# A change to a kernel

A Trainium2 kernel in Tile. Each change is traced through the code before it is run; then its result is given, and at the end why.

## The inputs

From the reference program:

~~~python
D_MODEL = 1024
BATCH = 1
SEQ = 512
DEPTH = 2
N_MIXERS = 2
CHUNK = 64
RMS_EPS = 1e-6
RWKV_HEAD = 64
RWKV_HEADS = D_MODEL // RWKV_HEAD
DECAY_LORA = max(32, int(round(1.8 * D_MODEL ** 0.5 / 32)) * 32)
A_LORA = max(32, int(round(1.8 * D_MODEL ** 0.5 / 32)) * 32)
GATE_LORA = max(32, int(round(0.6 * D_MODEL ** 0.8 / 32)) * 32)
GN_EPS = 64e-5
N_SHIFT_MIX = 6
SGU_BLOCK = 128
D_SGU = D_MODEL
SGU_GROUPS = 8
SGU_GROUP_DIM = D_SGU // SGU_GROUPS
LN_EPS = 1e-5
D_FF = -(-8 * D_MODEL // (3 * 256)) * 256
N_A = (DEPTH + 1) // N_MIXERS + (0 if N_MIXERS == 2 else 0)
N_B = DEPTH // N_MIXERS
kernel_name = "rwkv7_sgu_interleaved_sandwich_trunk"
_drawn_inputs = setup_inputs
def setup_inputs(seed: int = 0) -> dict:
    key = jax.random.key(seed)
    ks = jax.random.split(key, 32)
    D = D_MODEL
    nrm = lambda k, shape, scale: jax.random.normal(k, shape, jnp.float32) * scale
    return {
        "x": nrm(ks[0], (BATCH, SEQ, D), 1.0),
        "norm_gains": 1.0 + nrm(ks[1], (DEPTH, 4, D), 0.1),
        "rwkv_mix": jax.random.uniform(ks[2], (N_A, N_SHIFT_MIX, D), jnp.float32),
        "rwkv_w_rkv": nrm(ks[3], (N_A, 3, D, D), D ** -0.5),
        "rwkv_w0": jax.random.uniform(ks[4], (N_A, D), jnp.float32, -6.5, -1.5),
        "rwkv_w1": nrm(ks[5], (N_A, D, DECAY_LORA), D ** -0.5),
        "rwkv_w2": nrm(ks[6], (N_A, DECAY_LORA, D), 0.5 * DECAY_LORA ** -0.5),
        "rwkv_a0": nrm(ks[7], (N_A, D), 0.1),
        "rwkv_a1": nrm(ks[8], (N_A, D, A_LORA), D ** -0.5),
        "rwkv_a2": nrm(ks[9], (N_A, A_LORA, D), 0.5 * A_LORA ** -0.5),
        "rwkv_g1": nrm(ks[10], (N_A, D, GATE_LORA), D ** -0.5),
        "rwkv_g2": nrm(ks[11], (N_A, GATE_LORA, D), GATE_LORA ** -0.5),
        "rwkv_k_k": 0.85 + nrm(ks[12], (N_A, D), 0.05),
        "rwkv_k_a": 1.0 + nrm(ks[13], (N_A, D), 0.05),
        "rwkv_r_k": -0.04 + nrm(ks[14], (N_A, RWKV_HEADS, RWKV_HEAD), 0.02),
        "rwkv_gn_w": 1.0 + nrm(ks[15], (N_A, D), 0.1),
        "rwkv_gn_b": nrm(ks[16], (N_A, D), 0.02),
        "rwkv_w_o": nrm(ks[17], (N_A, D, D), D ** -0.5),
        "sgu_w_in": nrm(ks[18], (N_B, D, 2 * D_SGU), D ** -0.5),
        "sgu_b_in": nrm(ks[19], (N_B, 2 * D_SGU), 0.02),
        "sgu_ln_w": 1.0 + nrm(ks[20], (N_B, D_SGU), 0.1),
        "sgu_ln_b": nrm(ks[21], (N_B, D_SGU), 0.02),
        "sgu_ws": nrm(ks[22], (N_B, SGU_GROUPS, SGU_BLOCK, SGU_BLOCK), SGU_BLOCK ** -0.5),
        "sgu_bs": 1.0 + nrm(ks[23], (N_B, SGU_GROUPS, SGU_BLOCK), 0.1),
        "sgu_w_out": nrm(ks[24], (N_B, D_SGU, D), D_SGU ** -0.5),
        "ffn_w_gate": nrm(ks[25], (DEPTH, D, D_FF), D ** -0.5),
        "ffn_w_up": nrm(ks[26], (DEPTH, D, D_FF), D ** -0.5),
        "ffn_w_down": nrm(ks[27], (DEPTH, D_FF, D), D_FF ** -0.5),
    }
def setup_inputs(seed=0):
    import zlib
    import numpy as np
    out = dict(_drawn_inputs(seed))
    spreads = {}
    factors = {'rwkv_w1': 3.001,
     'rwkv_w2': 2.974,
     'rwkv_gn_b': 2.967,
     'sgu_b_in': 4.129,
     'sgu_ln_b': 7.808}
    for name, (base, spread) in spreads.items():
        noise = np.random.default_rng([zlib.crc32(name.encode()), seed]).standard_normal(out[name].shape)
        drawn = base * np.exp(spread * noise) if base else spread * noise
        out[name] = __import__('jax').numpy.asarray(drawn.astype(out[name].dtype))
    for name, factor in factors.items():
        out[name] = (out[name] * factor).astype(out[name].dtype)
    return out
~~~

## The kernel

This version passes the check below. Parts that the changes do not touch are left out, as marked.

~~~python
from contextlib import ExitStack
import concourse.bass as bass
import concourse.tile as tile
from concourse import mybir
from concourse.masks import make_identity
F32 = mybir.dt.float32
F32R = mybir.dt.float32r
I32 = mybir.dt.int32
AF = mybir.ActivationFunctionType
ALU = mybir.AluOpType
P = 128
T = 512
D = 1024
KT = D // P
TT = T // P
H2 = 8
C = 64
NC = T // C
DFF = 2816
NJ = DFF // P
RMS_EPS = 1e-6
# ... lines 22 to 30 stand in the diff
    def __init__(self, ctx, tc, ins, out):
        self.ctx, self.tc, self.nc = ctx, tc, tc.nc
        self.i = ins
        self.out = out
        nc = tc.nc
        ep = ctx.enter_context
        self.const = ep(tc.tile_pool(name="const", bufs=1))
        self.wp = ep(tc.tile_pool(name="wp", bufs=2))
        self.xp = ep(tc.tile_pool(name="xp", bufs=TT))
        self.f0p = ep(tc.tile_pool(name="f0p", bufs=2))
        self.gp = ep(tc.tile_pool(name="gp", bufs=2))
        self.sm = ep(tc.tile_pool(name="sm", bufs=4))
# ... lines 43 to 45 left out
        self.ps = ep(tc.tile_pool(name="ps", bufs=1, space=bass.MemoryType.PSUM))
# ... lines 47 to 49 left out
    def bank(self, tag, name):
        use = self.tags[tag]
        n = self.turn.get(use, 0)
        self.turn[use] = n + 1
        return self.ps.tile([P, 512], F32, name=name, tag=f"b{use[n % len(use)]}", bufs=1)
    def pa(self, name="pa"):
        return self.bank("pa", name)
    def pb(self, name="pb"):
        return self.bank("pb", name)
    def accs(self, half):
        return [self.bank("h1" if half else "h0", "acc") for _ in range(TT)]
    def slot(self, shape, dt, name, tag="s"):
        if tag == "x":
            return self.sx.tile(shape, dt, name=name, tag="x", bufs=XSLOTS)
        return self.sp.tile(shape, dt, name=name, tag="s", bufs=SLOTS)
    def split(self, hi, lo, src):
        self.nc.scalar.copy(hi, src)
        self.nc.vector.tensor_tensor(lo, src, hi.bitcast(F32), op=ALU.subtract)
    def weight(self, src, pool=False):
        nc = self.nc
        shape = [P] + list(src.shape[1:])
        raw = self.wp.tile(shape, F32, name="wraw", tag="wraw", bufs=2)
        nc.sync.dma_start(out=raw, in_=src)
        self.nw += 1
        wp = self.wx if self.wx and self.nw % 2 else self.wp
        hi = wp.tile(shape, F32R, name="whi", tag="whi", bufs=2)
        lo = wp.tile(shape, F32R, name="wlo", tag="wlo", bufs=2)
        if pool:
            nc.scalar.copy(hi, raw)
            nc.gpsimd.tensor_tensor(lo, raw, hi.bitcast(F32), op=ALU.subtract)
        else:
            self.split(hi, lo, raw)
        return hi, lo
    def mm3(self, out, lhs, rhs, start, stop):
        mm = self.nc.tensor.matmul
        mm(out, lhs[0], rhs[0], start=start, stop=False)
        mm(out, lhs[0], rhs[1], start=False, stop=False)
        mm(out, lhs[1], rhs[0], start=False, stop=stop)
    def rsqrt(self, ss, n, scale, eps):
        nc, sm = self.nc, self.sm
# ... lines 90 to 97 left out
        for _ in range(3):
# ... lines 99 to 102 left out
    def bcast_row(self, row):
        t = self.gp.tile([P, D], F32, name="gain", tag="gain", bufs=2)
        self.nc.gpsimd.dma_start(out=t, in_=row.partition_broadcast(P))
        return t
    def small(self, name):
        return self.sm.tile([P, 1], F32, name=name, tag=name, bufs=6 if name in ("rc", "rh") else 4)
# ... lines 109 to 128 left out
    def rows_T(self, xt, sums, bank):
# ... lines 130 to 133 left out
        for q in range(2):
            pt = bank("ptr")
# ... lines 136 to 140 left out
    def prenorm(self, col):
        hT = []
        def step(tt, xt, sums):
# ... lines 144 to 146 left out
            for kt, src in self.rows_T(xt, sums, lambda n: self.bank("tr", n)):
                g = self.vec[col][:, kt:kt + 1]
                hi, lo = hT[kt][:, 0, tok], hT[kt][:, 1, tok]
# ... lines 150 to 153 left out
        for tt in range(TT):
            junk = self.sm.tile([P, D], F32, name="hn", tag="hn", bufs=2)
            step(tt, xts[tt], [self.sumsq(xts[tt][:, c:c + 512], junk[:, c:c + 512]) for c in (0, 512)])
    def out_proj(self, acts, wrows, nk, row, xts, store=None, tail=6, step=None):
        nc = self.nc
        v = nc.vector
        gain = self.bcast_row(row)
        f0, part = [], []
        nu = nk // 2
        for half in range(2):
            cols = slice(half * 512, half * 512 + 512)
            acc = self.accs(half)
            def mms(k, tt, w):
                tok = slice(tt * P, (tt + 1) * P)
                hi, lo = acts(k)
                self.mm3(acc[tt], (hi[:, tok], lo[:, tok]), w, k == 0, k == nk - 1)
            def unit(u):
                hi, lo = self.weight(wrows(u)[:, :, cols])
                return [(hi[:, j, :], lo[:, j, :]) for j in range(2)]
            late = tail // 2 if half else 0
# ... lines 174 to 183 left out
            for tt in range(TT):
                hn = self.sm.tile([P, D], F32, name="hn", tag="hn", bufs=2)
                lo, hi = hn[:, 0:512], hn[:, 512:1024]
# ... lines 187 to 189 left out
                        ft = self.f0p.tile([P, 2, 512], F32, name="f0", tag="f0", bufs=2)
# ... lines 191 to 233 left out
    def load_features(self):
# ... lines 235 to 243 left out
        rows = self.sm.tile([P, D], F32, name="frows", tag="hn", bufs=2)[:, 0:P]
        self.vec, at = {}, 0
        vecT = self.const.tile([P, P], F32, name="vecT")
        for n, src, cnt in names:
            nc.sync.dma_start(out=rows[at:at + cnt, :], in_=src)
            self.vec[n] = vecT[:, at:at + cnt]
            at += cnt
        pt = self.pa("vt")
        nc.tensor.transpose(pt[:, 0:P], rows, self.ident)
        nc.vector.tensor_copy(vecT, pt[:, 0:P])
    def rwkv(self, nxt):
        nc, i, tc = self.nc, self.i, self.tc
        v, a, g = nc.vector, nc.scalar, nc.gpsimd
        mm = nc.tensor.matmul
        with ExitStack() as ctx:
            ep = ctx.enter_context
# ... lines 260 to 282 stand in the diff
                for j, op in ((0, ALU.is_gt), (1, ALU.is_ge)):
                    g.affine_select(out=mk2[r:r + 64, j, :], in_=mk2[r:r + 64, j, :], compare_op=op,
                                    fill=0.0, base=0, pattern=[[1, C]], channel_multiplier=-1)
            rmask = rp.tile([P, NC, C], mybir.dt.bfloat16, name="rmask")
            g.memset(rmask, 1.0)
            g.memset(rmask[:, :, 0:1], 0.0)
            bones = rp.tile([P, P], F32, name="bones")
            g.memset(bones, 0.0)
            g.memset(bones[0:64, 0:64], 1.0)
            g.memset(bones[64:128, 64:128], 1.0)
            halfb = rp.tile([P, 2, KT], F32, name="halfb")
            v.tensor_scalar(halfb[:, 0, :], self.vec["rwkv_w0"], 0.5, None, op0=ALU.mult)
            v.tensor_scalar(halfb[:, 1, :], self.vec["rwkv_a0"], -0.5, None, op0=ALU.mult)
            hka = rp.tile([P, 2, KT], F32, name="hka")
# ... lines 297 to 302 left out
            hsel = rp.tile([P, 2], F32, name="hsel")
# ... lines 304 to 322 left out
            def to_h(tt, xt, sums):
                for kt, src in self.rows_T(xt, sums, lambda n: self.bank("pl", n)):
                    dst = h[kt // 2][:, kt % 2, 1 + tt * P:1 + (tt + 1) * P]
# ... lines 326 to 337 left out
            omixv = lambda c, kt: omix[:, c * KT + kt:c * KT + kt + 1]
            def mixed(c, kt):
                t = e("xs")
                a.activation(t, hk(kt), AF.Copy, scale=omixv(c, kt))
                v.scalar_tensor_tensor(t, hs(kt), mixv(c, kt), t, op0=ALU.mult, op1=ALU.add)
                return t
            def mixed_split(c, nx):
                r = []
                for kt in range(KT):
                    t = mixed(c, kt)
                    if kt < nx:
                        s = xslot("xsx", [P, 2, T], F32R)
                    else:
                        s = s4("xsp", [P, 2, T], F32R)
                    self.split(s[:, 0, :], s[:, 1, :], t)
# ... lines 353 to 358 stand in the diff
                v.tensor_tensor(t, w1, mv.broadcast_to([P, KT, 2, 64]), op=ALU.mult)
            acc = self.bank("pt", "lora")
            for j, src in enumerate((hk, hs)):
                for kt in range(KT):
                    mm(acc, w1m[j][:, kt].rearrange("p j n -> p (j n)"), src(kt), start=j == 0 and kt == 0,
                       stop=j == 1 and kt == KT - 1)
            hf = el("hf")
            a.activation(hf[0:64], acc[0:64], AF.Tanh)
            v.tensor_copy(hf[64:128], acc[64:128])
            hid = rp.tile([P, 2, T], F32R, name="hid")
# ... lines 369 to 383 stand in the diff
                g1h, g1l = self.weight(i["rwkv_g1"][0].rearrange("(kt p) n -> p kt n", p=P)[:, :, 0:P])
                g1b = e2("g1b", (P, KT, 32))
                nc.sync.dma_start(out=g1b, in_=i["rwkv_g1"][0].rearrange("(kt p) n -> p kt n", p=P)[:, :, P:160])
                g1s = e2("g1s", (P, KT, 64), F32R)
                self.split(g1s[:, :, 0:32], g1s[:, :, 32:64], g1b)
                accA, accB = self.pb("gA"), self.pb("gB")
                for kt in range(KT):
                    xg = mixed(5, kt)
                    xgs = s4("xgs", [P, 2, T], F32R)
                    self.split(xgs[:, 0, :], xgs[:, 1, :], xg)
                    self.mm3(accA, (g1h[:, kt, :], g1l[:, kt, :]), (xgs[:, 0, :], xgs[:, 1, :]), kt == 0, kt == KT - 1)
                    if kt:
                        mm(accB[0:32], g1s[:, kt, 0:32], xgs[:, 1, :], start=False, stop=False)
                    mm(accB[0:64], g1s[:, kt, :], xgs[:, 0, :], start=kt == 0, stop=kt == KT - 1)
                    if kt == 0:
                        mm(accB[0:32], g1s[:, kt, 0:32], xgs[:, 1, :], start=False, stop=False)
                sgf = e("sgf")
                a.activation(sgf, accA, AF.Tanh, scale=0.5)
                v.tensor_scalar(sgf, sgf, 0.5, 0.5, op0=ALU.mult, op1=ALU.add)
                self.split(sg[:, 0, :], sg[:, 1, :], sgf)
                sb = e("sgbf")
                a.copy(sb[0:32], accB[32:64])
                v.tensor_tensor(sb[0:32], sb[0:32], accB[0:32], op=ALU.add)
                a.activation(sb[0:32], sb[0:32], AF.Tanh, scale=0.5)
                v.tensor_scalar(sb[0:32], sb[0:32], 0.5, 0.5, op0=ALU.mult, op1=ALU.add)
# ... lines 409 to 416 stand in the diff
                        hi, lo = self.weight(wrkv[2].rearrange("(u j p) n -> u p j n", p=P, j=4)[u][:, :, cols])
                        for j in range(4):
                            kt = 4 * u + j
                            for tt in range(TT):
                                tok = slice(tt * P, (tt + 1) * P)
                                self.mm3(acc[tt // 2][:, (tt % 2) * 256:(tt % 2) * 256 + 256],
                                         (xs[kt][:, 0, tok], xs[kt][:, 1, tok]), (hi[:, j, :], lo[:, j, :]),
                                         kt == 0 and tt % 2 == 0, kt == KT - 1 and tt % 2 == 1)
                    for n in range(2):
                        t = e("vev")
                        a.copy(t, acc[n])
                        nc.sync.dma_start(out=Vd.rearrange("(n j p) f -> n p j f", p=P, j=2)[n][:, :, cols],
                                          in_=t.rearrange("p (j f) -> p j f", j=2))
            fv = lambda n, p: self.vec[n][:, p:p + 1]
            def small_split(name, src_fn, b):
                raw = rp.tile([P, 2 * P], F32, name=name, tag="ss_raw", bufs=1)
                src_fn(raw, slice(b * 2 * P, (b + 1) * 2 * P))
                hi = rp.tile([P, 2 * P], F32R, name=name + "h", tag="ss_hi", bufs=2)
                lo = rp.tile([P, 2 * P], F32R, name=name + "l", tag="ss_lo", bufs=2)
                self.split(hi, lo, raw)
                return hi, lo
            def load_wa2(raw, cs):
                nc.sync.dma_start(out=raw[0:64], in_=i["rwkv_w2"][0][:, cs])
# ... lines 440 to 462 stand in the diff
                cum = e2("cum")
                for q in q2:
                    v.tensor_tensor_scan(cum[:, q], rmask.rearrange("p c t -> p (c t)"), tw[:, q], 0.0, op0=ALU.mult, op1=ALU.add)
                Pp = e2("Pp", (P, 2, NC, C + 1))
                Ppf = Pp.rearrange("p q c t -> p (q c) t")
                g.memset(Ppf[:, :, 0:1], 1.0)
                a.activation(Ppf[:, :, 1:C + 1], flat(cum).rearrange("p (c t) -> p c t", t=C), AF.Exp, scale=-DECAY)
                Pi = cum
                a.activation(flat(Pi), flat(cum), AF.Exp, scale=DECAY, bias=lnh[:, 0:1])
                v.tensor_copy(pc, Pp[:, :, :, C])
                kp = e2("kp")
                for q in q2:
                    v.tensor_scalar(kp[:, q, :], ta[:, q, :], hka[:, 0, pr(q):pr(q) + 1], hka[:, 1, pr(q):pr(q) + 1],
                                    op0=ALU.mult, op1=ALU.add)
                g.tensor_tensor(flat(kp), flat(kp), flat(k), op=ALU.mult)
# ... lines 478 to 484 stand in the diff
                a.activation(flat(ri), flat(ri), AF.Exp, scale=-0.5)
# ... lines 486 to 556 stand in the diff
                g.tensor_tensor(LAs, LAs, m16.unsqueeze(1).unsqueeze(3).broadcast_to([P, 16, 4, 16]), op=ALU.mult)
                LXd, Dmd = diag(LX), diag(Dm)
                for j in range(15):
                    n = 15 - j
                    tm = rp.tile([P, 2, 64], F32, name="tm", tag="tm", bufs=1)
                    tv = tm[:, :, 0:n * (j + 1)].rearrange("p b (i c) -> p b i c", c=j + 1)
# ... lines 563 to 579 stand in the diff
                quarters = [(64 * hd + 32 * x, hd, x) for hd in q2 for x in q2]
                Qp = self.bank("pt", "Qp")
                for u in range(16):
                    for z, hd, x in quarters:
                        mm(Qp[z:z + 32, u * 32:(u + 1) * 32], LAu[z:z + 32, u, 32 * x:32 * x + 32], Dn[z:z + 32, u, x, :],
                           start=True, stop=True)
                Qs = el("Qs", (P, 16, 32))
                v.tensor_tensor(Qs, Qp.rearrange("p (u s) -> p u s", s=32), id32.unsqueeze(1).broadcast_to([P, 16, 32]), op=ALU.add)
                Np = self.bank("pt", "Np")
                Tp = self.bank("pt", "Tp")
                for u in range(16):
                    for z, hd, x in quarters:
                        if x == 0:
                            mm(Np[z:z + 32, u * 32:(u + 1) * 32], Dt[z:z + 32, u, x, :], Qs[z:z + 32, u, :], start=True, stop=True)
# ... lines 594 to 602 left out
                Q2p = self.bank("pt", "Q2p")
                for u in range(16):
                    for z in (0, 64):
                        mm(Q2p[z + 32:z + 64, u * 32:(u + 1) * 32], LAu[z:z + 32, u, 32:64], Dn2[z:z + 32, u, :],
                           start=True, stop=True)
                Q2 = el("Q2", (P, 16, 32))
                a.copy(Q2[32:64].rearrange("p u s -> p (u s)"), Q2p[32:64, :])
                v.tensor_copy(Q2[96:128].rearrange("p u s -> p (u s)"), Q2p[96:128, :])
                T2p = self.bank("pt", "T2p")
                for u in range(16):
                    for hd in q2:
                        z = 64 * hd
                        mm(T2p[z:z + 32, u * 32:(u + 1) * 32], Q2[z + 32:z + 64, u, :], bdT[z + 32:z + 64, u, hd, 32:64],
                           start=True, stop=True)
                for hd, cp in ((0, a.copy), (1, v.tensor_copy)):
# ... lines 618 to 624 stand in the diff
                    a.copy(mt.rearrange("p c f -> p (c f)"), mp)
                    for hd in range(2):
                        rows, other = head[hd], head[1 - hd]
                        gh = self.bank("pt", "gh")
# ... lines 629 to 641 stand in the diff
                    for hd in range(2):
                        nc.sync.dma_start(out=su[64 * (1 - hd):64 * (1 - hd) + 64, :, hd, :], in_=vv[:, :, hd, :])
                        if c == 0:
                            g.memset(su[64 * hd:64 * hd + 64, :, hd, :], 0.0)
                    return su
                su = new_su(0)
                for c in range(NC):
                    hh, cc = c // 4, c % 4
# ... lines 650 to 672 stand in the diff
                        su = nsu
                return Y
            def group_norm(b, o, Y, tts):
                n, n4 = len(tts), 4 * len(tts)
                ts = slice(tts[0], tts[-1] + 1)
                last = b == 3
                m = v if last else g
                fs = slice(b * 2 * P, (b + 1) * 2 * P)
                y4 = Y[:, ts].rearrange("p t q (h v) -> p (t q h) v", h=2)
                yf = Y[:, ts].rearrange("p t q f -> p t (q f)")
                mu = self.sm.tile([P, n4], F32, name="mu", tag="mu", bufs=2)
                v.tensor_reduce(mu, y4, axis=mybir.AxisListType.X, op=ALU.add)
                v.tensor_scalar(mu, mu, 1.0 / 64, None, op0=ALU.mult)
                v.tensor_tensor(y4, y4, mu.unsqueeze(2).broadcast_to([P, n4, C]), op=ALU.subtract)
                sq = self.sm.tile([P, n4, C], F32, name="hn", tag="hn", bufs=2)
# ... lines 688 to 695 left out
                for q in range(2):
                    g.tensor_tensor(Vn[:, :, q], Vn[:, :, q],
                                    o["BN"][:, ts, q].unsqueeze(3).broadcast_to([P, n, 2, C]), op=ALU.mult)
                gw = self.gnw[:, fs].unsqueeze(1).broadcast_to([P, n, 2 * P])
                gb = self.gnb[:, fs].unsqueeze(1).broadcast_to([P, n, 2 * P])
                vf = Vn.rearrange("p t q h v -> p t (q h v)")
                g.tensor_tensor(vf, vf, gb, op=ALU.add)
                m.tensor_tensor(yf, yf, gw, op=ALU.mult)
                v.tensor_tensor(yf, yf, vf, op=ALU.add)
            def finish(b, o, Y):
                for tts in ((0, 1), (2, 3)) if b == 3 else ((0, 1, 2, 3),):
                    group_norm(b, o, Y, tts)
                fs = slice(b * 2 * P, (b + 1) * 2 * P)
                gh, gl = small_split("g2", load_g2, b)
                raw = rp.tile([96, 2 * P], F32, name="g2r", tag="ss_raw", bufs=1)
                for r in (0, 32, 64):
                    nc.sync.dma_start(out=raw[r:r + 32], in_=i["rwkv_g2"][0][P:160, fs])
# ... lines 713 to 763 stand in the diff
                nc.sync.dma_start(out=xts[t], in_=i["x"][0, t * P:(t + 1) * P, :])
            wo = i["rwkv_w_o"][0].rearrange("(u j p) n -> u p j n", p=P, j=2)
            hT, step = self.prenorm("g02") if nxt else (None, None)
            self.out_proj(acts, lambda u: wo[u], KT, i["norm_gains"][0, 1], xts, tail=4, step=step)
            return xts, hT
    def sgu(self, xts, hT, step):
        nc, i = self.nc, self.i
        v, a, g = nc.vector, nc.scalar, nc.gpsimd
        mm = nc.tensor.matmul
# ... lines 773 to 777 left out
        for q in range(2):
            pt = self.pa("wst")
# ... lines 780 to 785 left out
        for half in range(2):
            cols = slice(D + half * 512, D + half * 512 + 512)
            hc = slice(half * 512, half * 512 + 512)
            acc = self.accs(half)
            for u in range(4):
                hi, lo = self.weight(w_in.rearrange("(u j p) n -> u p j n", p=P, j=2)[u][:, :, cols], pool=half == 0)
# ... lines 792 to 803 left out
        for tt in range(TT):
# ... lines 805 to 814 left out
        for m in range(KT):
            hi, lo = self.weight(w_in.rearrange("(kt p) n -> p kt n", p=P)[:, :, m * P:(m + 1) * P])
            acc = self.pa("u")
# ... lines 818 to 822 left out
        for m in range(8):
            acc = self.pa("s")
# ... lines 825 to 835 left out
def build(tc, ins, out, only=None):
    with ExitStack() as ctx:
# ... lines 838 to 847 left out
        if only != "rwkv":
            k.tags = BANKS
            k.fp = ctx.enter_context(tc.tile_pool(name="fp", bufs=1))
            k.wx = ctx.enter_context(tc.tile_pool(name="wx", bufs=2))
# ... lines 852 to 891 left out
~~~

## The check

Each version is built for the chip and then run in the instruction-level simulator with its race detector on. The run must end, and the outputs must be finite and agree with the reference within bounds. A version can fail by a data race, a semaphore race, a deadlock, NaN or inf, wrong values, a read of memory that it has not written, or a refusal by the build. The simulator fills memory that was never written with NaN and refuses most reads of bytes that still belong to an earlier tile. Tile gives a tile its slot at its first write; tiles of one tag take their slots in the order in which the code first writes them, while other ready work may be reordered; a deadlock over slots is found when the kernel is built.

## Change 1, to the kernel above

~~~diff
--- before.py
+++ after.py
@@ -22,9 +22,12 @@
 GN_EPS = 64e-5
 LN_EPS = 1e-5
 LN_HALF = -0.6931471805599453
-BANKS_RWKV = dict(pa=(0,), pl=(1, 2), pt=(3, 4), pb=(5, 6), pf=(7,), h0=(0, 1, 2, 3), h1=(4, 7, 5, 6), tr=(1, 2))
+BANKS_RWKV = dict(pa=(0,), pl=(1, 2), pt=(3, 4), pb=(5, 6), pe=(0, 7, 3, 4), us=(0,), yp=(7,), mp=(5,), pf=(6,),
+                  h0=(0, 1, 2, 3), h1=(4, 7, 5, 6), tr=(1, 2))
 BANKS = dict(pa=(3, 0, 4, 7), pb=(1, 2, 5, 6), h0=(1, 2, 5, 6), h1=(3, 0, 4, 7), tr=(1, 2, 5, 6))
 SLOTS = 17
+E2 = 7
+PLAN = "P0 P1 E0 P2 E1 P3 E2 E3 X0 F0 V0 V1 F1 B0 V2 V3 S0 F2 B1 N0 S1 F3 B2 N1 S2 B3 N2 S3 N3".split()
 XSLOTS = 13
 DECAY = 0.5 * 0.6065306597126334
 class Trunk:
@@ -260,23 +263,19 @@
             rp = ep(tc.tile_pool(name="rp", bufs=1))
             dp = ep(tc.tile_pool(name="dp", bufs=1, space=bass.MemoryType.DRAM))
             Vd = dp.tile([T, D], F32, name="Vd")
-            kd = dp.tile([KT, P, T], F32, name="kd")
-            rd = dp.tile([KT, P, T], F32, name="rd")
+            sa = [dp.tile([2, P, 2, T], F32, name="sa") for _ in range(4)]
+            sb = [dp.tile([P, 2, NC, 2, C], F32, name="sb") for _ in range(4)]
             od = dp.tile([KT, P, T], F32, name="od")
             def e(name, shape=(P, T), dt=F32):
                 return rp.tile(list(shape), dt, name=name, tag="e", bufs=2)
             def el(name, shape=(P, T), dt=F32):
                 return rp.tile(list(shape), dt, name=name, tag="el", bufs=2)
             def e2(name, shape=(P, 2, T), dt=F32):
-                return rp.tile(list(shape), dt, name=name, tag="e2", bufs=7)
+                return rp.tile(list(shape), dt, name=name, tag="e2", bufs=E2)
             def s4(name, shape, dt=F32):
                 return self.slot(shape, dt, name)
             def xslot(name, shape, dt=F32):
                 return self.xp.tile(shape, dt, name=name, tag="x", bufs=TT)
-            def wslot(name, shape, tag):
-                return self.wp.tile(shape, F32, name=name, tag=tag, bufs=2)
-            def gslot(name, shape):
-                return self.gp.tile(shape, F32, name=name, tag="gain", bufs=2)
             mk2 = rp.tile([P, 2, C], F32, name="mk2")
             g.memset(mk2, 1.0)
             for r in (0, 64):
@@ -353,6 +352,9 @@
                     r.append(s)
                 return r
             wrkv = i["rwkv_w_rkv"][0]
+            q2 = range(2)
+            units = [(hh, q) for hh in range(2) for q in q2]
+            head = [slice(0, 64), slice(64, 128)]
             w1m = [s4("w1m", [P, KT, 2, 64]) for _ in range(2)]
             for t, m in ((w1m[0], omix), (w1m[1], self.vec["mix"])):
                 mv = m[:, 3 * KT:5 * KT].rearrange("p (j k) -> p k j", j=2).unsqueeze(3)
@@ -369,15 +371,18 @@
             self.split(hid[:, 0, :], hid[:, 1, :], hf)
             def feat_proj(w, xs, p):
                 acc = self.bank("pl", "proj")
-                hi, lo = self.weight(w.rearrange("(kt p) n -> p kt n", p=P)[:, :, p * P:(p + 1) * P], pool=p % 2 == 1)
+                hi, lo = self.weight(w.rearrange("(kt p) n -> p kt n", p=P)[:, :, p * P:(p + 1) * P], pool=True)
                 for kt in range(KT):
                     self.mm3(acc, (hi[:, kt, :], lo[:, kt, :]), (xs[kt][:, 0, :], xs[kt][:, 1, :]), kt == 0, kt == KT - 1)
                 return acc
-            def kr_proj(w, xs, dst, ps):
-                for p in ps:
-                    t = e("ev")
-                    a.copy(t, feat_proj(w, xs, p))
-                    nc.sync.dma_start(out=dst[p], in_=t)
+            def kr_proj(b):
+                o = []
+                for w, xs, n in ((wrkv[1], xk, "k"), (wrkv[0], xr, "r")):
+                    t = e2(n)
+                    for q in q2:
+                        a.copy(t[:, q, :], feat_proj(w, xs, 2 * b + q))
+                    o.append(t)
+                return o
             sg = rp.tile([P, 2, T], F32R, name="sg")
             sgb = rp.tile([96, T], F32R, name="sgb")
             def g_hidden():
@@ -409,8 +414,8 @@
                 a.copy(sgb[0:32], sb[0:32])
                 a.copy(sgb[32:64], sb[0:32])
                 v.tensor_tensor(sgb[64:96], sb[0:32], sgb[0:32].bitcast(F32), op=ALU.subtract)
-            def v_proj(xs):
-                for qt in range(4):
+            def v_proj(xs, qts):
+                for qt in qts:
                     cols = slice(qt * 256, qt * 256 + 256)
                     acc = [self.pb("v") for _ in range(2)]
                     for u in range(2):
@@ -440,23 +445,21 @@
                 nc.sync.dma_start(out=raw[64:128], in_=i["rwkv_a2"][0][:, cs])
             def load_g2(raw, cs):
                 nc.sync.dma_start(out=raw, in_=i["rwkv_g2"][0][0:P, cs])
-            q2 = range(2)
             flat = lambda t: t.rearrange("p q t -> p (q t)")
-            def early(b):
+            full = lambda t: t.rearrange("p b r -> p (b r)")[:, 0:1024].rearrange("p (t s) -> p t s", s=32)
+            diag = lambda t: t[:, :, 0:512].rearrange("p b (t s) -> p b t s", s=32)
+            def early(b, k, r):
                 wh, wl = small_split("wa2", load_wa2, b)
-                pc = self.sm.tile([P, 2, NC], F32, name="pc", tag="pc", bufs=3)
+                pc = rp.tile([P, 2, NC], F32, name="pc", tag="pc", bufs=4)
                 pr = lambda q: 2 * b + q
                 fcs = lambda q: slice(q * P, (q + 1) * P)
-                k, r = e2("k"), e2("r")
-                nc.sync.dma_start(out=k, in_=kd[2 * b:2 * b + 2].rearrange("q p t -> p q t"))
-                nc.sync.dma_start(out=r, in_=rd[2 * b:2 * b + 2].rearrange("q p t -> p q t"))
                 tw, ta = e2("tw"), e2("ta")
                 for q in q2:
-                    acc = self.pa("w")
+                    acc = self.bank("pe", "w")
                     self.mm3(acc, (wh[0:64, fcs(q)], wl[0:64, fcs(q)]), (hid[0:64, 0, :], hid[0:64, 1, :]), True, True)
                     a.activation(tw[:, q, :], acc, AF.Tanh, scale=0.5, bias=halfb[:, 0, pr(q):pr(q) + 1])
                 for q in q2:
-                    acc = self.pa("a")
+                    acc = self.bank("pe", "a")
                     self.mm3(acc, (wh[64:128, fcs(q)], wl[64:128, fcs(q)]), (hid[64:128, 0, :], hid[64:128, 1, :]), True, True)
                     a.activation(ta[:, q, :], acc, AF.Tanh, scale=-0.5, bias=halfb[:, 1, pr(q):pr(q) + 1])
                 v.tensor_scalar(flat(tw), flat(tw), 1.0, None, op0=ALU.add)
@@ -478,7 +481,7 @@
                 ri = tw
                 for q in q2:
                     a.activation(ri[:, q, :], k[:, q, :], AF.Square, scale=fv("rwkv_k_k", pr(q)))
-                    ssp = self.pa("ssp")
+                    ssp = self.bank("pe", "ssp")
                     mm(ssp, bones, ri[:, q, :], start=True, stop=True)
                     v.tensor_scalar(ri[:, q, :], ssp, 1e-24, None, op0=ALU.max)
                 a.activation(flat(ri), flat(ri), AF.Ln)
@@ -486,71 +489,73 @@
                 kk = k
                 for q in q2:
                     v.scalar_tensor_tensor(kk[:, q, :], k[:, q, :], nkk[:, pr(q):pr(q) + 1], ri[:, q, :], op0=ALU.mult, op1=ALU.mult)
-                return dict(k=kk, r=r, ta=ta, kp=kp, Pp=Pp, Pi=Pi, pc=pc)
-            def late(b, o):
-                kk, r, ta, kp, Pp, Pi, pc = (o[n] for n in ("k", "r", "ta", "kp", "Pp", "Pi", "pc"))
-                pr = lambda q: 2 * b + q
-                LA = gslot("LA", [P, 2, NC, C]) if b == 0 else wslot("LA", [P, 2, NC, C], "wlo")
+                sv = lambda t: flat(t).rearrange("p (c t) -> p c t", t=C)
+                ma = ri
+                v.tensor_tensor(sv(ma), sv(kk), Ppf[:, :, 0:C], op=ALU.mult)
+                v.scalar_tensor_tensor(flat(kk), flat(ta), -1.0, flat(kk), op0=ALU.add, op1=ALU.mult)
+                v.tensor_tensor(flat(kk), flat(kk), flat(Pi), op=ALU.mult)
+                bps = self.bank("pe", "bps")
+                for q in q2:
+                    v.scalar_tensor_tensor(ta[:, q, :], r[:, q, :], fv("rwkv_r_k", pr(q)), kp[:, q, :], op0=ALU.mult, op1=ALU.mult)
+                    for c in range(NC):
+                        tt, par = c // 2, c % 2
+                        mm(bps[par * 64:par * 64 + 64, (tt * 2 + q) * 2:(tt * 2 + q) * 2 + 2], ta[:, q, c * C:(c + 1) * C],
+                           hsel, start=True, stop=True)
+                BN = rp.tile([P, TT, 2, 2], F32, name="bn", tag="bn", bufs=4)
+                v.tensor_copy(BN.rearrange("p t q h -> p (t q h)"), bps[:, 0:16])
+                g.tensor_tensor(sv(r), sv(r), Ppf[:, :, 1:C + 1], op=ALU.mult)
+                g.tensor_tensor(flat(kp), flat(kp), flat(Pi), op=ALU.mult)
+                nc.sync.dma_start(out=sa[b][0], in_=ma)
+                nc.sync.dma_start(out=sa[b][1], in_=r)
+                for hd in range(2):
+                    for n, t in ((hd, kk), (1 - hd, kp)):
+                        nc.sync.dma_start(out=sb[b][head[hd], :, :, n, :].rearrange("p q c t -> p (q c) t"), in_=sv(t)[head[hd]])
+                return dict(pc=pc, BN=BN)
+            def front(b, o):
+                pc = o["pc"]
+                MV, ST, BX = {}, {}, {}
+                for hh in range(2):
+                    st = ST[hh] = e2("ST", (P, 2, 4, 2, C))
+                    nc.sync.dma_start(out=st.rearrange("p q c n t -> p q (c n t)"),
+                                      in_=sb[b][:, :, 4 * hh:4 * hh + 4].rearrange("p q c n t -> p q (c n t)"))
+                    for q in q2:
+                        mv = MV[hh, q] = s4("MV", [P, 2, 4, 2, C])
+                        for hd in range(2):
+                            for n in range(2):
+                                nc.sync.dma_start(out=mv[head[hd], n, :, hd],
+                                                  in_=sa[b][n, head[hd], q, 4 * hh * C:4 * hh * C + 4 * C].rearrange("p (c t) -> p c t", t=C))
+                LA = e2("LA", (P, 2, NC, C))
                 LX = self.f0p.tile([P, 2, 528], F32, name="LX", tag="f0", bufs=2)
                 Dm = self.f0p.tile([P, 2, 528], F32, name="Dm", tag="f0", bufs=2)
-                full = lambda t: t.rearrange("p b r -> p (b r)")[:, 0:1024].rearrange("p (t s) -> p t s", s=32)
-                diag = lambda t: t[:, :, 0:512].rearrange("p b (t s) -> p b t s", s=32)
                 for hd in range(2):
                     g.memset(LA[64 * hd + 32:64 * hd + 64, :, :, 0:32], 0.0)
                 g.memset(full(Dm), 0.0)
                 g.memset(Dm.rearrange("p b r -> p (b r)")[:, 0:1024:33], 1.0)
-                units = [(hh, q) for hh in range(2) for q in q2]
-                head = [slice(0, 64), slice(64, 128)]
-                ch = lambda t, rows, hh, q: t[rows, q].rearrange("p (c t) -> p c t", t=C)[:, 4 * hh:4 * hh + 4]
-                MV, ST, BX = {}, {}, {}
                 for hh, q in units:
-                    mv = MV[hh, q] = s4("MV", [P, 4, 2, 2, C])
-                    cs = slice(4 * hh, 4 * hh + 4)
-                    for hd in range(2):
-                        rows = head[hd]
-                        v.tensor_tensor(mv[rows, :, 0, hd, :], ch(kk, rows, hh, q), Pp[rows, q, cs, 0:C], op=ALU.mult)
-                        g.tensor_tensor(mv[rows, :, 1, hd, :], ch(r, rows, hh, q), Pp[rows, q, cs, 1:C + 1], op=ALU.mult)
-                v.scalar_tensor_tensor(flat(kk), flat(ta), -1.0, flat(kk), op0=ALU.add, op1=ALU.mult)
-                for hh in range(2):
-                    stt = s4("ST", [P, 2, 4, 2, C]) if b == 0 else wslot("ST", [P, 2, 4, 2, C], "whi")
-                    for q in q2:
-                        st = ST[hh, q] = stt[:, q]
-                        for hd in range(2):
-                            rows = head[hd]
-                            v.tensor_tensor(st[rows, :, hd, :], ch(kk, rows, hh, q), ch(Pi, rows, hh, q), op=ALU.mult)
-                            g.tensor_tensor(st[rows, :, 1 - hd, :], ch(kp, rows, hh, q), ch(Pi, rows, hh, q), op=ALU.mult)
-                bps = self.pa("bps")
-                for q in q2:
-                    v.scalar_tensor_tensor(r[:, q, :], r[:, q, :], fv("rwkv_r_k", pr(q)), kp[:, q, :], op0=ALU.mult, op1=ALU.mult)
-                    for c in range(NC):
-                        tt, par = c // 2, c % 2
-                        mm(bps[par * 64:par * 64 + 64, (tt * 2 + q) * 2:(tt * 2 + q) * 2 + 2], r[:, q, c * C:(c + 1) * C],
-                           hsel, start=True, stop=True)
-                BN = self.sm.tile([P, TT, 2, 2], F32, name="bn", tag="bn", bufs=3)
-                v.tensor_copy(BN.rearrange("p t q h -> p (t q h)"), bps[:, 0:16])
-                for hh, q in units:
-                    st, mv = ST[hh, q], MV[hh, q]
-                    bx = BX[hh, q] = (xslot if b == 0 and hh == 0 else s4)("BX", [P, 4, 3, C])
+                    st, mv = ST[hh][:, q], MV[hh, q]
+                    bx = BX[hh, q] = s4("BX", [P, 4, 3, C])
                     for hd in range(2):
                         rows, other = head[hd], head[1 - hd]
                         lm = self.bank("pl", "lm")
                         for cc in range(4):
-                            mm(lm[:, cc * P:(cc + 1) * P], st[rows, cc].rearrange("p a t -> p (a t)"), mv[rows, cc, :, hd, :],
-                               start=True, stop=True)
+                            mm(lm[:, cc * P:(cc + 1) * P], st[rows, cc].rearrange("p n t -> p (n t)"), mv[rows, :, cc, hd, :], start=True, stop=True)
                         lv = lm.rearrange("p (c a t) -> p c a t", c=4, a=2)
                         la = LA[:, q, 4 * hh:4 * hh + 4]
-                        v.tensor_tensor(mv[other, :, :, hd, :], lv[other], mk2[other].unsqueeze(1).broadcast_to([64, 4, 2, C]),
-                                        op=ALU.mult)
+                        v.tensor_tensor(mv[other, :, :, hd].rearrange("p a c t -> p c a t"), lv[other],
+                                        mk2[other].unsqueeze(1).broadcast_to([64, 4, 2, C]), op=ALU.mult)
                         for z, x in ((64 * hd, 0), (64 * hd + 32, 32)):
                             a.copy(la[z:z + 32, :, x:C], lv[z:z + 32, :, 0, x:C])
                         a.copy(bx[rows, :, 1, :], lv[rows, :, 1, :])
                     g.tensor_tensor(bx[:, :, 1, :], bx[:, :, 1, :], mk2[:, 1:2, :].broadcast_to([P, 4, C]), op=ALU.mult)
-                    sf = st.rearrange("p c a t -> p c (a t)")
+                    sf = st.rearrange("p c n t -> p c (n t)")
                     g.tensor_tensor(sf, sf, pc[:, q, 4 * hh:4 * hh + 4].unsqueeze(2).broadcast_to([P, 4, 2 * C]), op=ALU.mult)
                     pt = self.bank("pl", "bkt")
                     for cc in range(4):
                         nc.tensor.transpose(pt[:, cc * P:(cc + 1) * P], sf[:, cc], self.ident)
                     a.copy(bx[:, :, 0:3:2, :], pt.rearrange("p (c h f) -> p c h f", c=4, h=2))
+                o.update(MV=MV, BX=BX, LA=LA, LX=LX, Dm=Dm)
+            def back(b, o):
+                MV, BX, LA, LX, Dm = (o[n] for n in ("MV", "BX", "LA", "LX", "Dm"))
                 v.transpose(full(LX), LA.rearrange("p q c (x t) -> p t (q c x)", x=2))
                 LAu = LA.rearrange("p q c t -> p (q c) t")
                 LAs = LA.rearrange("p q c (x t) -> p (q c) x t", t=16)
@@ -563,17 +568,17 @@
                     v.tensor_tensor(tv, LXd[:, :, j + 1:16, j:j + 1].broadcast_to([P, 2, n, j + 1]),
                                     Dmd[:, :, j:j + 1, 0:j + 1].broadcast_to([P, 2, n, j + 1]), op=ALU.mult)
                     v.tensor_tensor(Dmd[:, :, j + 1:16, 0:j + 1], Dmd[:, :, j + 1:16, 0:j + 1], tv, op=ALU.add)
-                Dt = (gslot if b == 0 else xslot)("Dt", [P, 16, 2, 32])
+                Dt = e2("Dt", (P, 16, 2, 32))
                 Dn = self.sm.tile([P, 16, 2, 32], F32, name="hn", tag="hn", bufs=2)
                 v.transpose(Dn.rearrange("p u x s -> p s (u x)"), full(Dm).rearrange("p t s -> p s t"))
                 v.transpose(Dt.rearrange("p u x t -> p t (u x)"), full(Dm))
                 MVt = {}
                 for hh in range(2):
-                    mt = xslot("MVt", [P, 2, 4, P]) if b == 0 else wslot("MVt", [P, 2, 4, P], "wraw")
+                    mt = e2("MVt", (P, 2, 4, P))
                     for q in q2:
                         pt = self.bank("pl", "mvt")
                         for cc in range(4):
-                            nc.tensor.transpose(pt[:, cc * P:(cc + 1) * P], MV[hh, q][:, cc, 0].rearrange("p h t -> p (h t)"),
+                            nc.tensor.transpose(pt[:, cc * P:(cc + 1) * P], MV[hh, q][:, 0, cc].rearrange("p h t -> p (h t)"),
                                                 self.ident)
                         MVt[hh, q] = mt[:, q]
                         a.copy(mt[:, q].rearrange("p c f -> p (c f)"), pt)
@@ -618,7 +623,7 @@
                     z = 64 * hd
                     cp(bdT[z:z + 32, :, hd, 32:64], T2p[z:z + 32, :].rearrange("p (u t) -> p u t", t=32))
                 for hh, q in units:
-                    mp, mt, mv, bx = self.bank("pt", "mp"), MVt[hh, q], MV[hh, q], BX[hh, q]
+                    mp, mt, mv, bx = self.bank("mp" if b else "pt", "mp"), MVt[hh, q], MV[hh, q], BX[hh, q]
                     for cc in range(4):
                         mm(mp[:, cc * P:(cc + 1) * P], bdT[:, q * NC + 4 * hh + cc].rearrange("p h t -> p (h t)"), mt[:, cc, :],
                            start=True, stop=True)
@@ -629,13 +634,12 @@
                         for cc in range(4):
                             mm(gh[:, cc * P:(cc + 1) * P], mt[rows, cc, :], bx[rows, cc, hd:hd + 2, :], start=True, stop=True)
                         gv = gh.rearrange("p (c a t) -> p c a t", c=4, a=2)
-                        a.copy(mv[rows, :, 0, hd, :], gv[rows, :, hd])
-                        v.tensor_tensor(mv[other, :, 0, hd, :], gv[other, :, hd], bx[other, :, 2 * hd, :], op=ALU.add)
-                        v.tensor_tensor(mv[:, :, 1, hd, :], gv[:, :, 1 - hd], mv[:, :, 1, hd, :], op=ALU.add)
-                return dict(MV=MV, pc=pc, BN=BN)
+                        a.copy(mv[rows, 0, :, hd], gv[rows, :, hd])
+                        v.tensor_tensor(mv[other, 0, :, hd], gv[other, :, hd], bx[other, :, 2 * hd, :], op=ALU.add)
+                        v.tensor_tensor(mv[:, 1, :, hd], gv[:, :, 1 - hd], mv[:, 1, :, hd], op=ALU.add)
             def scan(b, o):
                 MV, pc = o["MV"], o["pc"]
-                Y = (s4 if b == 0 else xslot)("Y", [P, TT, 2, P])
+                Y = xslot("Y", [P, TT, 2, P])
                 def new_su(c):
                     su = rp.tile([P, 2, 2, C], F32, name="su", tag="su", bufs=5)
                     vv = Vd[c * C:(c + 1) * C, 2 * b * P:2 * b * P + 2 * P].rearrange("t (q h v) -> t q h v", q=2, h=2)
@@ -650,23 +654,23 @@
                     tt, par = c // 2, c % 2
                     if c < NC - 1:
                         nsu = new_su(c + 1)
-                        us = self.pb("us")
+                        us = self.bank("us", "us")
                         for q in q2:
                             for hd in range(2):
                                 rows = slice(64 * hd, 64 * hd + 64)
-                                mm(us[rows, q * C:(q + 1) * C], MV[hh, q][:, cc, 0, hd, :], su[:, q, hd, :], start=True, stop=True)
+                                mm(us[rows, q * C:(q + 1) * C], MV[hh, q][:, 0, cc, hd, :], su[:, q, hd, :], start=True, stop=True)
                         for q in q2:
                             for hd in range(2):
                                 rows = slice(64 * hd, 64 * hd + 64)
                                 v.scalar_tensor_tensor(nsu[rows, q, hd, :], su[rows, q, hd, :], pc[rows, q, c:c + 1],
                                                        us[rows, q * C:(q + 1) * C], op0=ALU.mult, op1=ALU.add)
                     if par == 0:
-                        yp = self.pb("Yp")
+                        yp = self.bank("yp", "Yp")
                     yr = slice(64 * par, 64 * par + 64)
                     for q in q2:
                         for hd in range(2):
                             yc = slice(q * P + hd * C, q * P + hd * C + C)
-                            mm(yp[yr, yc], MV[hh, q][:, cc, 1, hd, :], su[:, q, hd, :], start=True, stop=True)
+                            mm(yp[yr, yc], MV[hh, q][:, 1, cc, hd, :], su[:, q, hd, :], start=True, stop=True)
                     if par == 1:
                         a.copy(Y[:, tt].rearrange("p q f -> p (q f)"), yp[:, 0:2 * P])
                     if c < NC - 1:
@@ -713,51 +717,56 @@
                 gx = rp.tile([96, 2 * P], F32R, name="g2x", tag="g2x", bufs=1)
                 a.copy(gx, raw)
                 v.tensor_tensor(gx[32:64], raw[32:64], gx[32:64].bitcast(F32), op=ALU.subtract)
-                ob = e2("ob")
+                obs = []
                 for q in range(2):
                     fc = slice(q * P, (q + 1) * P)
                     gps = self.bank("pf", "gate")
                     self.mm3(gps, (gh[:, fc], gl[:, fc]), (sg[:, 0, :], sg[:, 1, :]), True, False)
                     mm(gps, gx[:, fc], sgb, start=False, stop=True)
-                    gT = e("gT")
-                    a.copy(gT, gps)
+                    ob = e("ob")
+                    obs.append(ob)
+                    a.copy(ob, gps)
                     yt = self.bank("pf", "yt")
                     for tt in range(TT):
                         nc.tensor.transpose(yt[:, tt * P:(tt + 1) * P], Y[:, tt, q, :], self.ident)
-                    v.tensor_tensor(ob[:, q, :], yt, gT, op=ALU.mult)
-                if b == 3:
-                    return ob
-                nc.sync.dma_start(out=od[2 * b:2 * b + 2].rearrange("q p t -> p q t"), in_=ob)
+                    v.tensor_tensor(ob, yt, ob, op=ALU.mult)
+                    if b < 3:
+                        nc.sync.dma_start(out=od[2 * b + q], in_=ob)
+                return obs
             g_hidden()
-            xs = mixed_split(1, 4)
-            kr_proj(wrkv[1], xs, kd, range(H2))
-            xs = mixed_split(0, 4)
-            kr_proj(wrkv[0], xs, rd, range(2))
-            ops = {0: early(0)}
-            kr_proj(wrkv[0], xs, rd, range(2, H2))
-            xs = mixed_split(2, 0)
-            ops[0].update(late(0, ops[0]))
-            ops[1] = early(1)
-            v_proj(xs)
-            self.gnw = self.bcast_row(i["rwkv_gn_w"][0])
-            self.gnb = self.bcast_row(i["rwkv_gn_b"][0])
-            for b in range(4):
-                Y = scan(b, ops[b])
-                if b < 3:
-                    ops[b + 1].update(late(b + 1, ops[b + 1]))
-                if b < 2:
-                    ops[b + 2] = early(b + 2)
-                OB = finish(b, ops[b], Y)
+            xk = mixed_split(1, 4)
+            xr, kr, ops, Y = None, {}, {}, {}
+            for n in PLAN:
+                f, b = n[0], int(n[1])
+                if f == "P":
+                    if xr is None:
+                        xr = mixed_split(0, 0)
+                    kr[b] = kr_proj(b)
+                elif f == "E":
+                    ops[b] = early(b, *kr[b])
+                elif f == "X":
+                    xs = mixed_split(2, 4)
+                    self.gnw = self.bcast_row(i["rwkv_gn_w"][0])
+                    self.gnb = self.bcast_row(i["rwkv_gn_b"][0])
+                elif f == "V":
+                    v_proj(xs, [b])
+                elif f == "F":
+                    front(b, ops[b])
+                elif f == "B":
+                    back(b, ops[b])
+                elif f == "S":
+                    Y[b] = scan(b, ops[b])
+                else:
+                    OB = finish(b, ops[b], Y[b])
             oT = {}
             def acts(k):
                 if k not in oT:
-                    if k >= 6:
-                        oT["raw"] = OB
-                    elif k % 2 == 0:
-                        oT["raw"] = s4("oraw", [P, 2, T])
-                        nc.sync.dma_start(out=oT["raw"], in_=od[k:k + 2].rearrange("q p t -> p q t"))
+                    if k < 6 and k % 2 == 0:
+                        oraw = s4("oraw", [P, 2, T])
+                        nc.sync.dma_start(out=oraw, in_=od[k:k + 2].rearrange("q p t -> p q t"))
+                        oT["raw"] = [oraw[:, 0, :], oraw[:, 1, :]]
                     oT[k] = s4("oT", [P, 2, T], F32R)
-                    self.split(oT[k][:, 0, :], oT[k][:, 1, :], oT["raw"][:, k % 2, :])
+                    self.split(oT[k][:, 0, :], oT[k][:, 1, :], OB[k - 6] if k >= 6 else oT["raw"][k % 2])
                 return oT[k][:, 0, :], oT[k][:, 1, :]
             xts = [self.xp.tile([P, D], F32, name="x", tag="x", bufs=TT) for _ in range(TT)]
             for t in range(TT):
~~~

### Trace

1. The hunks in order.
 - Constants: `BANKS_RWKV` gains `pe`, `us`, `yp` and `mp`, and `pf` moves to bank 6. `E2 = 7` and `PLAN` are new.
 - DRAM: `kd` and `rd` become four `sa` and four `sb` tiles. Tag `e2` gets `bufs=E2`. `wslot` and `gslot` go.
 - `q2`, `units` and `head` move up.
 - `feat_proj` always uses `pool=True`. `kr_proj(b)` keeps `k` and `r` in `e2` tiles.
 - `v_proj` takes a list of quarters.
 - `early` takes `k, r`, uses `pe` banks, computes the products and stores them to `sa`/`sb`. `pc` and `BN` move to `rp` with 4 buffers.
 - `late` splits into `front` (loads, `LA`, `Dm` memset, `BX`) and `back` (`LX`, doubling, `Dt`, `MVt`).
 - The `MV` layout changes from [P,4,2,2,C] to [P,2,4,2,C]. `Y` always uses an x slot.
 - `scan` uses banks 0 and 7. `finish` uses two `e` tiles. The driver walks `PLAN`, and `acts` reads a list.

2. DRAM names. Do the loads read what was stored? `sb[b][head[hd], :, :, n, :]` receives kk at n = hd and kp at n = 1-hd. For rows 0-63, n = 0 is kk. For rows 64-127, n = 1 is kk. The old code had `st[rows, :, hd, :]` for kk and `1 - hd` for kp, so the meaning is the same. `sa[b][0]` is ma and `sa[b][1]` is r times Pp. The load `mv[head[hd], n, :, hd]` is [64,4,64], and its source is 256 elements viewed as [64,4,64], so the shapes agree. The local `sb = e("sgbf")` inside `g_hidden` is a function local and does not rebind the DRAM list.

3. Arithmetic order in `early`. `ma = ri = tw` is written from kk and Pp before kk is overwritten by (ta-1)*kk. Then kk is multiplied by Pi. `ta` is rewritten with r*r_k*kp only after its last use in kk. `r` and `kp` are scaled on GpSimd afterwards, and Tile's dependencies cover the reads. The old BN product used r and kp before scaling as well. The math closes.

4. Operands. GpSimd in the new lines touches `r`, `kp`, `Ppf`, `Pi`, `LA`, `Dm`, `bx`, `sf`, `pc` and `mk2`, all SBUF. `feat_proj` with `pool=True` subtracts SBUF tiles only. VectorE with one PSUM input, `lv[other]` or `gv[...]`, takes its other input from SBUF. `MV` slices: lhsT `MV[hh, q][:, 0, cc, hd, :]` is [128,64], and the indices match the layout.

5. Slots of tag `e2`, since `k` and `r` now stay in SBUF across `PLAN`. `g_hidden` uses `g1b` and `g1s`, which die there. `PLAN` opens `P0 P1 E0`.
 - P0 first writes k0 and r0: 2 slots.
 - P1 first writes k1 and r1: 4 slots.
 - E0: `tw, ta = e2("tw"), e2("ta")`, written by the Tanh activations: 6 slots.
 - `cum = e2("cum")`, written by the scan: 7 slots.
 - `Pp = e2("Pp", ...)`, first written by `g.memset(Ppf[:, :, 0:1], 1.0)`, is the eighth tile. `kp` is the ninth.

6. Can one of the seven be free when Pp is first written?
 - k0 is read in `AF.Square` and is then kk up to the `sb` store.
 - r0 is last read by the `sa[b][1]` store, after the multiply by `Ppf[:, :, 1:C + 1]`.
 - tw is `ri`, then `ma`, which is written as `kk` times `Ppf[:, :, 0:C]`.
 - ta is read for `kp` and again after `ma`.
 - cum is `Pi`, read up to the `flat(kk)` product and the kp product.
 - k1 and r1 are read only by `early(1, *kr[1])`, whose `tw` needs an `e2` slot that comes after Pp in first-write order.

 All seven therefore wait on work behind Pp. Could k1 and r1 be written after Pp instead? The first writes of a tag keep code order, and `kr_proj(1)` stands before `early(0)`, so no reordering helps. E0 alone needs seven tiles (k, r, tw, ta, cum, Pp, kp), and the two prefetched ones make nine. `E2 = 7` cannot hold them. This is a cycle over slots, visible when the kernel is built.

7. Later places: tag `f0`, two buffers. `front` calls `tile` for LX and Dm but writes only Dm (`g.memset(full(Dm), 0.0)`). LX is first written in `back` by `v.transpose(full(LX), ...)`. `PLAN` has `F0 ... F1 B0`, so the first writes run Dm0, Dm1, LX0. Dm0 is released only after the doubling that reads LX0. Dm1 is released only in B1. LX0 finds no slot, which makes a second independent cycle, unless the left-out lines change the tag's use. The printed `bufs=2` says they do not.

8. Tag `s`, 17 slots. With `mixed_split(1, 4)`, xk takes 4 s, and xr takes 8, so 12. Later xs takes 4, F0 takes 8, and F1 wants 8 more, 20 in total. BX1's last tiles wait for xs (freed after V3) or BX0 (freed after B0). V2, V3 and B0 first-write no s tile, so this one only delays and closes by itself.

9. Tag `x`, 4 slots: xk's four die after P3, then xs's four die after V3. Y0 at S0 follows, then Y1, Y2 and Y3 in code order, and the four Y tiles fit the four slots even if all are live. No cycle.

10. Banks. `pe` is (0, 7, 3, 4), shared with `pa` and `pt`, and the tiles are released after evacuation. `yp` spans two chunks on bank 7 while `us` uses bank 0. Each tag holds one tile with `bufs=1`. During S0 no `early` runs, so bank 7 has no rival whose first write must come between. `pb` in V2 and V3 uses banks 5 and 6, and those are finished before `mp` on 5. No conflict shows.

11. Space: `pc` and `bn` grow by one small buffer each, and `e2` stays at seven. A refusal for space is not suggested.

12. Weighing. The `e2` cycle in E0 is met first and holds on every schedule: seven live tiles and an eighth needed by all that could release them. The `f0` cycle would come second. Values, races and operands showed nothing ahead of it. The forecast is a deadlock over slots, reported at the build.

Verdict before the run: it deadlocks (chance of passing: 3 in 100).

### Result

The version deadlocked.

~~~text
DeadlockException: Deadlock detected!
Tile gain_4984 (needed by I-4985, InstDMACopy from kernel.py::108) is waiting for a slot of tag 'gain' (without tag= or offset=, a tile's tag is its name) of pool 'gp' (bufs=2); all of that tag's slots are held by gain_1478, gain_1480.
Tile g2_3341 (needed by I-3342, InstDMACopy from kernel.py::447) is waiting for a slot of tag 'ss_raw' of pool 'rp' (bufs=1); all of that tag's slots are held by wa2_1343.
Tile wa2h_1346 (needed by I-1348, InstTensorCopy from kernel.py::69) is waiting for a slot of tag 'ss_hi' of pool 'rp' (bufs=2); all of that tag's slots are held by wa2h_1042, wa2h_1259.
Tile xsx_1433 (needed by I-1434, InstTensorCopy from kernel.py::69) is waiting for a slot of tag 'x' of pool 'xp' (bufs=4); all of that tag's slots are held by xsx_469, xsx_475, xsx_481, xsx_487.
Tile xs_1442 (needed by I-1443, InstActivation from kernel.py::340) is waiting for a slot of tag 'e' of pool 'rp' (bufs=2); all of that tag's slots are held by xs_1430, xs_1436.
Tile Pp_856 (needed by I-857, InstMemset from kernel.py::471) is waiting for a slot of tag 'e2' of pool 'rp' (bufs=7); all of that tag's slots are held by cum_853, k_562, k_692, r_627, r_757, ta_831, tw_830.
Tile proj_975 (needed by I-982, InstMatmult from kernel.py::88) is waiting for a slot of tag 'b1' of pool 'ps' (bufs=1); all of that tag's slots are held by proj_910.
Tile proj_1007 (needed by I-1014, InstMatmult from kernel.py::88) is waiting for a slot of tag 'b2' of pool 'ps' (bufs=1); all of that tag's slots are held by proj_942.
Tile whi_1130 (needed by I-1132, InstTensorCopy from kernel.py::81) is waiting for a slot of tag 'whi' (without tag= or offset=, a tile's tag is its name) of pool 'wp' (bufs=2); all of that tag's slots are held by whi_1010, whi_978.
[cut]
~~~

## Trying a fix

Steps 5 and 6 found it: `Pp_856` waits for `e2` (bufs=7), held by cum, tw, ta, k_562, k_692, r_627 and r_757. Each P must follow the preceding E. Step 7's `f0` cycle, absent from the cut message, goes too: `Dm` is first written in `back`.

~~~diff
--- before.py
+++ after.py
@@ -28,5 +28,5 @@
 SLOTS = 17
 E2 = 7
-PLAN = "P0 P1 E0 P2 E1 P3 E2 E3 X0 F0 V0 V1 F1 B0 V2 V3 S0 F2 B1 N0 S1 F3 B2 N1 S2 B3 N2 S3 N3".split()
+PLAN = "P0 E0 P1 E1 P2 E2 P3 E3 X0 F0 V0 V1 F1 B0 V2 V3 S0 F2 B1 N0 S1 F3 B2 N1 S2 B3 N2 S3 N3".split()
 XSLOTS = 13
 DECAY = 0.5 * 0.6065306597126334
@@ -530,6 +530,4 @@
                 for hd in range(2):
                     g.memset(LA[64 * hd + 32:64 * hd + 64, :, :, 0:32], 0.0)
-                g.memset(full(Dm), 0.0)
-                g.memset(Dm.rearrange("p b r -> p (b r)")[:, 0:1024:33], 1.0)
                 for hh, q in units:
                     st, mv = ST[hh][:, q], MV[hh, q]
@@ -557,4 +555,6 @@
             def back(b, o):
                 MV, BX, LA, LX, Dm = (o[n] for n in ("MV", "BX", "LA", "LX", "Dm"))
+                g.memset(full(Dm), 0.0)
+                g.memset(Dm.rearrange("p b r -> p (b r)")[:, 0:1024:33], 1.0)
                 v.transpose(full(LX), LA.rearrange("p q c (x t) -> p t (q c x)", x=2))
                 LAu = LA.rearrange("p q c t -> p (q c) t")
~~~

Each `early` now fits its seven `e2` tiles, and its stores free them for the next P. `f0` holds only one `back`'s `Dm` and `LX`. No slot is added. The open risk is F1: its `BX` exceeds the 17 `s` slots and stalls banks 1 and 2, so B0 waits too; V2 and V3 need neither and should free four slots. Left-out lines may hide another slot user. A pass is likely. Chance of passing: 77 in 100.

The patched version passed the check.

The run confirms that the reordered `PLAN` and the moved `Dm` memsets together let the version pass the check; neither hunk ran alone, and nothing ran on a chip. "its stores free them" holds for four tiles: `ta` goes after the `bps` matmuls, `cum` and `Pp` after their products. "Each P must follow the preceding E" holds while all seven stay in `e2` and `E2` is 7. Given up: `k` and `r` prefetched past an `early`, and the `Dm` fill in `front`.

## Why change 1 failed

The rule is the stated one: a slot is taken at first write, in code order within a tag, and is freed only by the tile's last use.

Before the change, `early` loaded `k` and `r` from `kd` and `rd`, so projections done ahead held no `e2` slot and one `early` fitted the seven.

The same rule governs `f0`: the old `late` wrote `Dm` and `LX` and finished with both before the next `late`.

On a chip. The build stops while the instructions are being ordered, so no program exists and nothing reaches a chip.

The trace in hindsight. The forecast was right; steps 5 and 6 decided it.

Step 8 says "V2, V3 and B0 first-write no s tile", but part of `back` is left out, so for B0 that rests on unseen lines. Its other way out, BX0 freed after B0, was not open: F1's waiting `BX` keeps `lm` in banks 1 and 2, which B0's `mvt` needs, so the slots had to come from xs after V3. The patched version keeps that order of F1, B0, V2 and V3 and passed, so the delay did close there.

Step 7's second cycle (Dm0, Dm1, then LX0 in two `f0` slots) follows from the printed code. The message as printed does not show it, and it was not run on its own. The patched version does not have it, since `Dm` is now first written in `back`.

The pass of the patched version suggests that the layout, the banks and the slots of tags `s` and `x` were sound there.

To carry over. When a change prefetches tiles into a shared tag, or moves a first write in one, list the tag's first writes in code order and count the tiles still live at each one. If they fill the tag's slots and every holder waits on work behind the next first write, the build deadlocks; count a tile from its first write, not from its tile() call.
